# A change to a kernel

A Trainium2 kernel in raw Bass. Each change is traced through the code before it is run; then its result is given, and at the end why.

## The inputs

From the reference program:

~~~python
D_MODEL = 1024
BATCH = 1
SEQ = 256
DEPTH = 2
HEAD_DIM = 64
MOBA_HEADS = 8
MOBA_BLOCK = 256
MOBA_TOPK = 3
SB_HEADS = 8
MLA_HEADS = 8
MLA_Q_LORA = 256
MLA_KV_LORA = 128
MLA_NOPE = 64
MLA_ROPE = 32
MLA_V = 64
MLA_QK = MLA_NOPE + MLA_ROPE
ROPE_THETA = 500000.0
PARTIAL_ROT = HEAD_DIM // 4
Q_BLOCK = 128
D_FF = 2816
N_BRANCH = 3
BRANCH_W = 512
N_SUB = 3
EPS = 1e-6
MOBA_W = MOBA_HEADS * HEAD_DIM
SB_W = SB_HEADS * HEAD_DIM
SPLIT_1 = 3 * MOBA_W
SPLIT_2 = SPLIT_1 + 3 * SB_W
SPLIT_3 = SPLIT_2 + MLA_Q_LORA
SPLIT_4 = SPLIT_3 + MLA_KV_LORA
SPLIT_5 = SPLIT_4 + MLA_ROPE
N_IN = SPLIT_5 + N_BRANCH * D_MODEL
CHUNK = 64
N_MIXERS = 2
N_LAYERS_A = (DEPTH + 1) // 2
N_LAYERS_B = DEPTH // 2
A_HEADS = 8
A_HEAD_DIM = 64
A_V_DIM = 2 * A_HEAD_DIM
T5_BUCKETS = 32
T5_MAX_DIST = 1024
B_HEADS = 16
B_HEAD_DIM = D_MODEL // B_HEADS
LEFT_CHUNKS = 8
BAND = (LEFT_CHUNKS + 1) * CHUNK
MAX_REL = 256
N_EXPERTS = 16
N_GROUPS = 4
E_PER_GROUP = N_EXPERTS // N_GROUPS
TOPK_GROUPS = 1
def setup_inputs(seed=0):
    out = dict(first_inputs(seed))
    for name, value in second_inputs(seed + 1).items():
        if name != "x":
            out[name + "_2"] = value
    return out
def setup_inputs(seed=0):
    import zlib
    import numpy as np
    out = dict(_drawn_inputs(seed))
    spreads = {}
    factors = {'mla_q_norm': 3.23,
     'ada_b_2': 4.241,
     'norm_mix_g_2': 8.0,
     'norm_ffn_g_2': 3.979,
     't5_bias_2': 3.646,
     'a_q_gain_2': 8.0,
     'a_k_gain_2': 8.0,
     'a_lambda_2': 3.836,
     'a_subln_g_2': 8.0,
     'b_q_gain_2': 8.0,
     'b_k_gain_2': 8.0,
     'b_rel_bias_2': 8.0}
    for name, (base, spread) in spreads.items():
        noise = np.random.default_rng([zlib.crc32(name.encode()), seed]).standard_normal(out[name].shape)
        drawn = base * np.exp(spread * noise) if base else spread * noise
        out[name] = __import__('jax').numpy.asarray(drawn.astype(out[name].dtype))
    for name, factor in factors.items():
        out[name] = (out[name] * factor).astype(out[name].dtype)
    return out
~~~

## The kernel

This version passes the check below. Parts that the changes do not touch are left out, as marked.

~~~python
from contextlib import ExitStack
import math
import numpy as np
import concourse.bass as bass
from concourse import mybir
F32 = mybir.dt.float32
F32R = mybir.dt.float32r
ACT = mybir.ActivationFunctionType
ALU = mybir.AluOpType
AX = mybir.AxisListType.X
P = 128
S = 256
# ... lines 13 to 24 left out
EXP, EF = 16, 512
# ... lines 26 to 29 left out
BLK = 256
# ... lines 31 to 37 left out
MOE_BLOCKS = EXP * EF // BLK
# ... lines 39 to 58 left out
def make_plan():
# ... lines 60 to 69 left out
    for l in range(DEPTH):
        k = 3 * DEPTH + 2 * l
        which = "ab"[l]
# ... lines 73 to 76 left out
        steps += [("norm", k + 1), ("route", l), ("ffn", k + 1, MOE_BLOCKS, "moe"), ("resid", k + 1)]
    kinds = ("n", "u", "th", "tf", "hid", "req", "src", "x", "ev", "sc", "pr", "ov", "st", "mg", "sq", "mx", "hn")
# ... lines 79 to 81 left out
    for step in steps:
        plan.append((step, dict(at)))
        kind = step[0]
        uses = {
            "norm": dict(u=4, th=4, tf=4, req=1, src=1),
            "proj": dict(n=2 * step[1], ev=step[1]) if kind == "proj" else None,
            "rope_p": dict(src=1), "rope_m": dict(src=1), "mla_norm": dict(req=1, src=1),
            "mla_T": dict(u=2, th=2, tf=2), "mla_up": dict(n=2, ev=2),
            "qkT": dict(u=4 if "pairs" in step else 8),
            "stick": dict(sc=8, pr=8, ov=8, st=8),
            "merge": dict(n=18, u=6, th=6, mg=6), "out": dict(n=4, u=2, tf=2),
            "resid": dict(x=1, req=1 if step[1:] and isinstance(step[1], int) and step[1] < 6 else 0),
            "head_norm": dict(req=1, src=1, sq=2, hn=1), "out_norm": dict(req=1, src=1, sq=1),
            "diff": dict(sc=16, mx=16, pr=16, u=8, ov=8), "route": dict(u=2, th=1),
        }
        if kind == "ffn":
            nb = step[2]
            used = dict(n=3 * nb, u=nb + 2, th=nb, tf=2, hid=nb)
            if step[3]:
                used.update(u=MOE_TURNS, th=MOE_HIGHS)
# ... lines 102 to 104 left out
        elif kind == "backT":
            used = dict(u=4, th=4, tf=4) if step[1] == "subln" else dict(u=4, th=4)
# ... lines 107 to 112 left out
MOE_TURNS = 2 + 8 + 5 * EXP + MOE_BLOCKS
MOE_HIGHS = 4 * EXP + MOE_BLOCKS
def moe_gather_at(u0, e):
    return u0 if e == 0 else u0 + 6 + 7 * (e - 1)
def moe_scatter_at(u0, g):
    if g == 0:
        return u0 + 5
    if g >= MOE_BLOCKS - 3:
        return u0 + 11 + 7 * (EXP - 2) + g - (MOE_BLOCKS - 3)
# ... lines 122 to 125 left out
def build(nc, wstream, xin, const_in, vec_in, bgate_in, lam_in, rbias_in, t5_in, t5hot_in, rel_in, rw_in, out):
# ... lines 127 to 130 left out
    with ExitStack() as ctx:
# ... lines 132 to 194 left out
        tr_full = sem("tr_full")
        tr_free = sem("tr_free")
        th_ready = sem("th_ready")
# ... lines 198 to 309 left out
        def _(act):
# ... lines 311 to 338 left out
            def take_hi(b, rounds, dst, plain, width=512):
                for r in range(rounds):
                    if plain:
                        act.wait_ge(tr_full, b["u"] + r + 1)
# ... lines 343 to 348 left out
                    act.activation(d, src[:, 0:w], ACT.Copy).then_inc(th_ready, 1)
            def ffn(b, nb):
# ... lines 351 to 359 left out
                def turn_hi(g, u, i=0):
                    act.wait_ge(tr_full, u + 1 + 2 * i)
                    if not isinstance(i, int) or g >= 1:
                        act.wait_ge(pe_used, n0 + 3 * g + 1 - N_ADA + 1 + PARTS + STAGES * i)
                    act.activation(hid_hi, tr[:, u % 2, :], ACT.Copy).then_inc(th_ready, 1)
                def block_(g, i=0):
                    hi(n0 + 3 * g - 1, i)
                    silu(g - 1, i)
                    hi(n0 + 3 * g, i)
                    hi(n0 + 3 * g + 1, i)
                    turn_hi(g - 1, u_of(g - 1), i)
                def u_of(g):
                    return u0 + 2 + g
                for g in range(1, 1 + peeled):
                    block_(g)
                with act.Fori(0, turns) as i:
                    block_(1 + peeled, i)
                    block_(2 + peeled, i)
                silu(nb - 1)
                hi(n0 + 3 * nb - 1)
                turn_hi(nb - 1, u_of(nb - 1))
                ahead(n0 + 3 * nb)
            def moe(b, l):
                n0, g0 = b["n"], b["hid"]
                u0, th_u = b["u"] + 2 + 8, None
                def chunk_of(g):
                    return n0 if g == 0 else n0 + 3 * g - 1
                def silu(g, i=0):
                    act.wait_ge(pe_used, chunk_of(g) + 1 - N_ADA + 1 + PARTS + 12 * i)
                    if not isinstance(i, int) or g >= 2:
                        act.wait_ge(hid_ready, g0 + g - 1 + 4 * i)
                    act.activation(pair[:, 0, g % 2, :], gu[:, g % 2, 0:BLK], ACT.Silu).then_inc(sg_ready, 1)
                def turn_hi(g, u, i=0):
                    act.wait_ge(tr_full, u + 1 + 14 * i)
                    if not isinstance(i, int) or g >= 1:
                        act.wait_ge(pe_used, n0 + 3 * g + 1 - N_ADA + 1 + PARTS + 12 * i)
                    act.activation(hid_hi, tr[:, u % 2, :], ACT.Copy).then_inc(th_ready, 1)
                def gather_hi(e, u, i=0):
                    for r in range(4):
                        act.wait_ge(tr_full, u + r + 1 + 14 * i)
                        dst = hT_hi[:, 2 * r:2 * r + 2, (e % 2) * P:(e % 2 + 1) * P]
                        act.activation(dst, tr[:, (u + r) % 2, 0:2 * P].rearrange("p (k s) -> p k s", k=2),
                                       ACT.Copy).then_inc(th_ready, 1)
                def expert(e, i=0):
                    for g in (2 * e, 2 * e + 1):
                        if g:
                            hi(chunk_of(g), i, 2)
                            silu(g - 1, i)
                            hi(chunk_of(g) + 1, i, 2)
                            hi(chunk_of(g) + 2, i, 2)
                            turn_hi(g - 1, moe_scatter_at(u0, g - 1), i)
                    if not (isinstance(i, int) and e == EXP - 1):
                        gather_hi(e + 1, moe_gather_at(u0, e + 1), i)
                gather_hi(0, u0)
                expert(0)
                with act.Fori(0, (EXP - 2) // 2) as i:
                    expert(1, i)
                    expert(2, i)
                expert(EXP - 1)
                silu(MOE_BLOCKS - 1)
                hi(n0 + 3 * MOE_BLOCKS - 1)
                turn_hi(MOE_BLOCKS - 1, moe_scatter_at(u0, MOE_BLOCKS - 1))
                ahead(n0 + 3 * MOE_BLOCKS)
            def soft(b, heads):
                for a in range(heads):
                    act.wait_ge(m_ready, b["mx"] + a + 1)
                    s = (b["sc"] + a) % 2
                    for q, (lo, w) in enumerate(((0, 128), (128, 256))):
                        ins = act.activation(prob[:, s, lo:lo + w], prob[:, s, lo:lo + w], ACT.Exp,
                                             bias=nmax[:, s, q:q + 1], accum_out=rsum[:, s, q:q + 1])
                    ins.then_inc(p_ready, 1)
            ahead(N_ADA)
            for step, b in plan:
                kind = step[0]
                if kind == "norm":
                    k = step[1]
                    act.wait_ge(x_ready, k) if k else act.wait_ge(mod_ready, 1)
                    squares(b, [(x[:, t, :], D) for t in range(NT)])
                    take_hi(b, 4, hT_hi, False)
                elif kind == "ffn" and not step[3]:
                    ffn(b, step[2])
                elif kind == "ffn":
# ... lines 442 to 448 stand in the diff
                        act.nop().then_inc(th_ready, MOE_HIGHS - MOE_BLOCKS)
                elif kind == "resid" and step[1] < 6:
                    act.wait_ge(pe_used, b["n"] - N_ADA + PARTS)
                    for t in range(NT):
                        ins = act.activation(tok[:, 1, :], acc[:, 2 * t:2 * t + 2, :].rearrange("p a c -> p (a c)"),
                                             ACT.Square, scale=D ** -0.5, accum_out=ss[:, t:t + 1])
                        if t < NT - 1:
                            own(ins)
                    ins.then_inc(rs_req, 1)
                elif kind == "proj":
                    blocks = step[1]
                    def evac(j):
                        act.wait_ge(pe_used, b["n"] + 2 * j + 2 - N_ADA + PARTS)
                        w = 512 if j < 6 else PROJ_W - 6 * 512
                        act.activation(proj[:, :, 512 * j:512 * j + w], acc[:, 2 * (j % 2):2 * (j % 2) + 2, 0:w],
                                       ACT.Copy).then_inc(ev_ready, 1)
                    for j in range(blocks):
                        if j:
                            hi(b["n"] + 2 * j)
                            hi(b["n"] + 2 * j + 1)
                            evac(j - 1)
                    evac(blocks - 1)
                    ahead(b["n"] + 2 * blocks)
                elif kind == "soft":
                    soft(b, 16 if step[1] == "band" else 8)
                elif kind == "diff":
                    soft(b, 16)
                elif kind == "stick":
                    def soften(a):
                        act.wait_ge(s_free, b["sc"] + a + 1)
                        s = a % 2
                        own(act.activation(mixp_of(a), prob[:, s, :], ACT.Abs))
                        own(act.activation(mixp_of(a), mixp_of(a), ACT.Exp, scale=-1.0))
                        act.activation(mixp_of(a), mixp_of(a), ACT.Ln, bias=1.0).then_inc(soft_ready, 1)
                    def mixp_of(a):
                        return tok[:, a % 2, 0:384]
                    def weigh(a):
                        act.wait_ge(arg_ready, b["st"] + a + 1)
                        if a >= 2:
                            act.wait_ge(o_full, b["ov"] + a - 1)
                        act.activation(probT[:, a % 2, :], prob[:, a % 2, :], ACT.Exp).then_inc(p_ready, 1)
                    soften(0)
                    for a in range(NH):
                        if a + 1 < NH:
                            soften(a + 1)
                        weigh(a)
                elif kind == "mla_norm":
                    act.wait_ge(ev_ready, b["ev"])
                    c0 = 6 * 512
                    act.wait_ge(o_full, b["ov"])
                    squares(b, [(proj[:, t, c0 + o:c0 + o + w], w) for o, w in ((0, QL), (QL, KVL)) for t in range(NT)])
                elif kind == "mla_T":
                    take_hi(b, 2, yT_hi, False, (512, 256))
                elif kind == "mla_up":
                    n = b["n"]
                    q_out = acc[:].rearrange("p (t a) c -> p t (a c)", t=NT)
                    act.wait_ge(pe_used, n + 1 - N_ADA + PARTS)
                    act.activation(proj[:, :, MQ:MQ + NH * QK_C], q_out[:, :, 0:NH * QK_C], ACT.Copy).then_inc(ev_ready, 1)
                    act.wait_ge(pe_used, n + 2 - N_ADA + PARTS)
                    for t in range(NT):
                        kv = q_out[:, t, :].rearrange("p (h e) -> p h e", h=NH)
                        act.activation(proj[:, t, MK:MK + 768].rearrange("p (h e) -> p h e", h=NH)[:, :, 0:NOPE],
                                       kv[:, :, 0:NOPE], ACT.Copy)
                        for h in (0, 4):
                            v = proj[:, t, mla_value_col(h):mla_value_col(h) + 4 * HD]
                            ins = act.activation(v.rearrange("p (h e) -> p h e", h=4), kv[:, h:h + 4, NOPE:128], ACT.Copy)
                    ins.then_inc(ev_ready, 1)
                    ahead(n + 2)
                elif kind == "merge":
                    l = step[1]
                    def load_bias(j):
                        if j >= 2:
                            act.wait_ge(z_ready, b["mg"] + j - 1)
                        c = 512 * j
                        act.dma_start(tf[:, j % 2, :], bgate_in[l, c:c + 512].partition_broadcast(P)).then_inc(
                            bg_in[j % 2], 16)
                    act.wait_ge(tr_free, b["u"] + 2)
                    load_bias(0)
                    load_bias(1)
                    def sigmoid(j):
                        act.wait_ge(z_ready, b["mg"] + j + 1)
                        flat = pair[:].rearrange("p a t c -> p (a t c)")
                        act.activation(flat, flat, ACT.Sigmoid).then_inc(e_ready, 1)
                        if j + 2 < 6:
                            load_bias(j + 2)
                    for j in range(6):
# ... lines 535 to 540 left out
                        if j % 2 == 0:
                            for r in range(2):
                                u = b["u"] + j + r
                                act.wait_ge(tr_full, u + 1)
                                d = yT_hi[:, 2 * r:2 * r + 2, :].rearrange("p a s -> p (a s)")
                                act.activation(d, tr[:, u % 2, :], ACT.Copy).then_inc(th_ready, 1)
# ... lines 547 to 564 left out
                elif kind == "route":
                    act.wait_ge(tr_full, b["u"] + 1)
                    act.activation(rt[:, 0, :], tr[:, b["u"] % 2, 0:NT * EXP], ACT.Exp, scale=-1.0).then_inc(th_ready, 1)
        @block.vector
        def _(dve):
# ... lines 570 to 586 left out
            def take_lo(b, rounds, dst_hi, dst_lo, cols=None, width=(512, 512, 512, 512)):
                def rest(r):
                    dve.wait_ge(th_ready, b["th"] + r + 1)
                    w = width[r]
                    src = tf[:, (b["tf"] + r) % 2, 0:w] if cols else tr[:, (b["u"] + r) % 2, 0:w]
                    dve.tensor_tensor(flat(dst_lo[:, 2 * r:2 * r + w // S, :]), src,
                                      flat(dst_hi[:, 2 * r:2 * r + w // S, :]).bitcast(F32),
                                      ALU.subtract).then_inc(tr_free, 1)
                for r in range(rounds):
                    if cols:
                        dve.wait_ge(tr_full, b["u"] + r + 1)
# ... lines 598 to 608 left out
            def gate_row(b, k, u, between=None):
                dve.wait_ge(tr_free, u + 2)
# ... lines 611 to 615 left out
                for r in range(2):
                    dve.wait_ge(tr_full, u + r + 1)
                    dve.tensor_copy(tok[:, 0, r * 512:(r + 1) * 512], tr[:, (u + r) % 2, :]).then_inc(tr_free, 1)
            dve.nop().then_inc(tr_free, 2)
# ... lines 620 to 676 left out
            def ffn(b, k, nb, moe):
                peeled, turns = block_order(nb)
                n0, g0, th0, u0 = b["n"], b["hid"], b["th"], b["u"] + 2
# ... lines 680 to 691 left out
                def turn_lo(g, i=0):
                    dve.wait_ge(th_ready, th0 + g + 1 + 2 * i)
                    dve.tensor_tensor(hid_lo, tr[:, (u0 + g) % 2, :], hid_hi.bitcast(F32),
                                      ALU.subtract).then_inc(tr_free, 1)
# ... lines 696 to 711 left out
            def moe(b, k, l):
                n0, g0, th0 = b["n"], b["hid"], b["th"]
# ... lines 714 to 721 left out
                def th_at(g=None, e=None):
# ... lines 723 to 726 left out
                    if g >= MOE_BLOCKS - 3:
                        return th0 + 9 + 6 * (EXP - 2) + g - (MOE_BLOCKS - 3)
                    return th0 + 9 + 6 * ((g + 1) // 2 - 1) + (g + 1) % 2
                def gather_lo(e, i=0):
                    u = moe_gather_at(u0, e)
                    for r in range(4):
                        dve.wait_ge(th_ready, th_at(e=e) + r + 1 + 12 * i)
                        dst = hT_lo[:, 2 * r:2 * r + 2, (e % 2) * P:(e % 2 + 1) * P]
                        dve.tensor_copy(dst, tr[:, (u + r) % 2, 2 * P:4 * P].rearrange("p (k s) -> p k s", k=2)
                                        ).then_inc(tr_free, 1)
                    dve.wait_ge(tr_full, u + 5 + 14 * i)
                    dve.tensor_copy(pickT[:, e % 2, :], tr[:, (u + 4) % 2, 0:S]).then_inc(tr_free, 1)
                def hidden(g, i=0):
                    dve.wait_ge(sg_ready, g0 + g + 1 + 4 * i)
                    dve.tensor_tensor(pair[:, 1, g % 2, :], pair[:, 0, g % 2, :], gu[:, g % 2, BLK:2 * BLK],
                                      ALU.mult).then_inc(hid_ready, 1)
                def turn_lo(g, i=0):
                    dve.wait_ge(th_ready, th_at(g=g) + 1 + 12 * i)
                    dve.tensor_tensor(hid_lo, tr[:, moe_scatter_at(u0, g) % 2, :], hid_hi.bitcast(F32),
                                      ALU.subtract).then_inc(tr_free, 1)
                def expert(e, i=0):
                    for g in (2 * e, 2 * e + 1):
                        if g:
                            lo(n0 + 3 * g - 1, i, 2)
                            hidden(g - 1, i)
                            lo(n0 + 3 * g, i, 2)
                            if g % 2 and not (isinstance(i, int) and e == EXP - 1):
                                select(e + 1, i)
                            lo(n0 + 3 * g + 1, i, 2)
                            turn_lo(g - 1, i)
                    if not (isinstance(i, int) and e == EXP - 1):
                        gather_lo(e + 1, i)
                gate_row(b, k, b["u"])
                for r in range(8):
                    part, t, half = r // 4, r // 2 % 2, r % 2
                    u = b["u"] + 2 + r
                    dve.wait_ge(tr_full, u + 1)
                    dve.tensor_copy((h_hi, h_lo)[part][:, t, half * 512:(half + 1) * 512],
                                    tr[:, u % 2, :]).then_inc(tr_free, 1)
                select(0)
                gather_lo(0)
                expert(0)
                with dve.Fori(0, (EXP - 2) // 2) as i:
                    expert(1, i)
                    expert(2, i)
                expert(EXP - 1)
                hidden(MOE_BLOCKS - 1)
                lo(n0 + 3 * MOE_BLOCKS - 1)
                turn_lo(MOE_BLOCKS - 1)
                ahead(n0 + 3 * MOE_BLOCKS)
            def soft_max_in(b, a, mask, scale):
                s = a % 2
                dve.wait_ge(s_full, b["sc"] + a + 1)
                dve.scalar_tensor_tensor(prob[:, s, :], gu[:, s, 0:384], scale, cst(mask),
                                         ALU.mult, ALU.add).then_inc(s_free, 1)
                dve.wait_ge(s_free, b["sc"] + a + 1)
                dve.tensor_reduce(nmax[:, s, 0:1], prob[:, s, 0:128], AX, ALU.max, negate=True)
                dve.tensor_reduce(nmax[:, s, 1:2], prob[:, s, 128:384], AX, ALU.max, negate=True).then_inc(m_ready, 1)
            def turn_prob(b, h):
                dve.wait_ge(tr_full, b["u"] + h + 1)
                if h >= 2:
                    dve.wait_ge(o_full, b["ov"] + h - 1)
                dve.tensor_copy(probT[:, h % 2, :], tr[:, (b["u"] + h) % 2, 0:384]).then_inc(tr_free, 1)
            def rotate(x1, x2, cos, sin, w, o1=None, o2=None):
                shape = x1.shape[1:]
                def tmp(i):
                    v = rope_t[:, i, 0:w]
                    return v.rearrange("p (h f) -> p h f", h=shape[0]) if len(shape) == 2 else v
                dve.tensor_tensor(tmp(0), x1, cos, ALU.mult)
                dve.tensor_tensor(tmp(1), x2, sin, ALU.mult)
                dve.tensor_tensor(tmp(2), x1, sin, ALU.mult)
                own(dve.tensor_tensor(tmp(3), x2, cos, ALU.mult))
                dve.tensor_tensor(x1 if o1 is None else o1, tmp(0), tmp(1), ALU.subtract)
                own(dve.tensor_tensor(x2 if o2 is None else o2, tmp(2), tmp(3), ALU.add))
            for step, b in plan:
                kind = step[0]
                if kind == "norm":
                    k = step[1]
                    dve.wait_ge(rs_done, b["req"] + 1)
                    for t in range(NT):
                        ins = dve.tensor_scalar(tok[:, t, :], x[:, t, :], rs[:, t:t + 1], None, ALU.mult)
                    ins.then_inc(src_ready, 1)
                    take_lo(b, 4, hT_hi, hT_lo,
                            lambda c: (mod[:, 3 * k + 1, c:c + 1], mod[:, 3 * k, c:c + 1], ALU.add))
                elif kind == "ffn" and not step[3]:
                    ffn(b, step[1], step[2], False)
                elif kind == "ffn":
# ... lines 814 to 820 stand in the diff
                        dve.nop().then_inc(tr_free, MOE_TURNS - MOE_BLOCKS - 2)
                        dve.nop().then_inc(pick_ready, EXP)
                elif kind == "resid":
                    k = step[1]
                    dve.wait_ge(tr_free, b["u"] + 2)
                    if k < 6:
                        dve.wait_ge(rs_done, b["req"] + 1)
                    else:
                        dve.wait_ge(pe_used, b["n"] - N_ADA + PARTS)
                    for t in range(NT):
                        a = flat(acc[:, 2 * t:2 * t + 2, :])
                        if k < 6:
                            own(dve.scalar_tensor_tensor(tok[:, 1, :], a, rs[:, t:t + 1], tok[:, 0, :],
                                                         ALU.mult, ALU.mult))
                        else:
                            own(dve.tensor_tensor(tok[:, 1, :], a, tok[:, 0, :], ALU.mult))
                        ins = dve.tensor_tensor(x[:, t, :], x[:, t, :], tok[:, 1, :], ALU.add)
                        if t < NT - 1:
                            own(ins)
                    ins.then_inc(x_ready, 1)
                elif kind == "proj":
                    for j in range(2, 2 * step[1]):
                        lo(b["n"] + j)
                elif kind == "rope_p":
                    dve.wait_ge(ev_ready, b["ev"])
                    half = ROT // 2
                    for t in range(NT):
                        heads = proj[:, t, 0:1024].rearrange("p (h e) -> p h e", e=HD)
                        c = CONST["cos_p"][0] + t * half
                        cos = const[:, c:c + half].unsqueeze(1).to_broadcast([P, 16, half])
                        c = CONST["sin_p"][0] + t * half
                        sin = const[:, c:c + half].unsqueeze(1).to_broadcast([P, 16, half])
                        rotate(heads[:, :, 0:half], heads[:, :, half:ROT], cos, sin, 16 * half)
                    dve.nop().then_inc(src_ready, 1)
                elif kind == "rope_m":
                    dve.wait_ge(ev_ready, b["ev"])
                    half = ROPE // 2
                    for t in range(NT):
                        c, s_ = CONST["cos_m"][0] + t * half, CONST["sin_m"][0] + t * half
                        kr = proj[:, t, PROJ_W - ROPE:PROJ_W]
                        rotate(kr[:, 0:half], kr[:, half:ROPE], const[:, c:c + half], const[:, s_:s_ + half], half)
                        cos = const[:, c:c + half].unsqueeze(1).to_broadcast([P, NH, half])
                        sin = const[:, s_:s_ + half].unsqueeze(1).to_broadcast([P, NH, half])
                        q = proj[:, t, MQ:MQ + 768].rearrange("p (h e) -> p h e", h=NH)
                        rotate(q[:, :, NOPE:NOPE + half], q[:, :, NOPE + half:QK_C], cos, sin, NH * half)
                        km = proj[:, t, MK:MK + 768].rearrange("p (h e) -> p h e", h=NH)
                        own(dve.tensor_copy(km[:, :, NOPE:QK_C], kr.unsqueeze(1).to_broadcast([P, NH, ROPE])))
                    dve.nop().then_inc(src_ready, 1)
                elif kind == "qkT":
                    rounds = 4 if step[1] == "pairs" else 8
                    rows = QK_C if step[1] == "mla" else P
                    for r in range(rounds):
                        u = b["u"] + r
                        dve.wait_ge(tr_full, u + 1)
                        dst, src = flat(qk[0:rows, 2 * r:2 * r + 2, :]), tr[0:rows, u % 2, :]
                        if step[1] != "wide":
                            dve.tensor_copy(dst, src).then_inc(tr_free, 1)
                        elif r < 4:
                            dve.tensor_scalar(dst, src, col(step[4] + "_q", 0), HD ** -0.5,
                                              ALU.mult, ALU.mult).then_inc(tr_free, 1)
                        else:
                            dve.tensor_scalar(dst, src, col(step[4] + "_k", 0), None, ALU.mult).then_inc(tr_free, 1)
                    if step[2] != 1536:
                        ahead(b["n"])
                elif kind == "soft":
                    which = step[1]
                    heads, mask, scale, out_col = {
                        "moba": (NH, "causal", HD ** -0.5, Y_COL[0]), "mla": (NH, "causal", QK_C ** -0.5, Y_COL[2]),
                        "band": (16, "chunked", 1.0, 0)}[which]
                    inv_at = {}
                    def emit_out(h):
                        s = h % 2
                        dve.wait_ge(o_full, b["ov"] + h + 1)
                        dve.wait_ge(dve_up, inv_at[h])
                        for q in range(NT):
                            ins = dve.tensor_scalar(proj[:, q, out_col + h * HD:out_col + (h + 1) * HD],
                                                    acc[:, s, q * P:q * P + HD], rinv[:, s, q:q + 1], None, ALU.mult)
                        ins.then_inc(o_free, 1)
                    soft_max_in(b, 0, mask, scale)
                    for h in range(heads):
                        if h + 1 < heads:
                            soft_max_in(b, h + 1, mask, scale)
                        turn_prob(b, h)
# ... lines 904 to 980 left out
                elif kind == "merge":
# ... lines 982 to 994 left out
                    for j in range(6):
# ... lines 996 to 1001 left out
                        if j % 2 == 0:
                            for r in range(2):
                                dve.wait_ge(th_ready, b["th"] + j + r + 1)
                                dve.tensor_tensor(flat(yT_lo[:, 2 * r:2 * r + 2, :]), tr[:, (b["u"] + j + r) % 2, :],
                                                  flat(yT_hi[:, 2 * r:2 * r + 2, :]).bitcast(F32),
                                                  ALU.subtract).then_inc(tr_free, 1)
# ... lines 1008 to 1047 left out
                elif kind == "route":
# ... lines 1049 to 1056 left out
                    dve.wait_ge(th_ready, b["th"] + 1)
                    dve.tensor_scalar(sc, sc, 1.0, None, ALU.add).then_inc(tr_free, 1)
                    dve.wait_ge(tr_free, b["u"] + 1 + 2)
# ... lines 1060 to 1097 left out
                    dve.wait_ge(tr_full, u + 1)
# ... lines 1099 to 1101 left out
                    dve.tensor_scalar(rank_f, rank_f, -1.0, None, ALU.add).then_inc(tr_free, 1)
                    dve.tensor_copy(fullest_i[:], fullest[:]).then_inc(count_ready, 1)
        @block.tensor
        def _(pe):
# ... lines 1106 to 1131 left out
            def turn(u, srcs, i=0, per=0):
                pe.wait_ge(tr_free, u + 1 + per * i)
# ... lines 1134 to 1136 left out
                ins.then_inc(tr_full, 1)
            def gate_row(b, u):
                for r in range(2):
                    pe.wait_ge(tf_ready, b["tf"] + r + 1)
                    pe.wait_ge(tr_free, u + r + 1)
                    pe.matmul(tr[:, (u + r) % 2, :], ones, tf[:, (b["tf"] + r) % 2, :], start=True,
                              stop=True).then_inc(tr_full, 1)
            def ffn(b, nb):
# ... lines 1145 to 1154 left out
                def down(n, g, first=False, last=False, i=0):
                    pe.wait_ge(tr_free, u0 + g + 1 + 2 + 2 * i)
# ... lines 1157 to 1163 left out
                pe.wait_ge(tr_free, b["u"] + 2)
# ... lines 1165 to 1174 left out
            def moe(b, l):
                n0, g0 = b["n"], b["hid"]
                u0 = b["u"] + 2 + 8
                def gather(e, i=0):
                    u = moe_gather_at(u0, e)
                    pe.wait_ge(pick_ready, l * EXP + e + 1 + 2 * i)
                    for r in range(4):
                        pe.wait_ge(tr_free, u + r + 1 + 14 * i)
# ... lines 1183 to 1188 left out
                        ins.then_inc(tr_full, 1)
                    turn(u + 4, [pickg[:, e % 2, t, :] for t in range(NT)], i, 14)
                def up(g, half, i=0):
                    e, n = g // 2, (n0 if g == 0 else n0 + 3 * g - 1) + half
                    if half == 0:
                        pe.wait_ge(tr_free, moe_gather_at(u0, e) + 4 + 1 + 2 + 14 * i)
                        if not isinstance(i, int) or g >= 2:
                            pe.wait_ge(hid_ready, g0 + g - 1 + 4 * i)
                    pe.wait_ge(chunk_ready, n + 1 + 12 * i)
                    slots = slice((e % 2) * P, (e % 2 + 1) * P)
                    for k in range(4):
                        c = slice(k * 512, (k + 1) * 512)
                        ins = mm3(gu[:, g % 2, :], hT_hi[:, 4 * half + k, slots], hT_lo[:, 4 * half + k, slots],
                                  w_hi[:, n % PARTS, c], w_lo[:, n % PARTS, c], half == 0 and k == 0, half == 1 and k == 3)
                    ins.then_inc(pe_used, 1)
                def scatter(g, i=0):
                    u = moe_scatter_at(u0, g)
                    pe.wait_ge(hid_ready, g0 + g + 1 + 4 * i)
                    pe.wait_ge(tr_free, u + 1 + 14 * i)
                    for k in range(2):
                        ins = pe.matmul(tr[:, u % 2, k * S:(k + 1) * S], pair[:, 1, g % 2, k * P:(k + 1) * P],
                                        pickT[:, (g // 2) % 2, :], start=True, stop=True)
                    ins.then_inc(tr_full, 1)
                def expert(e, i=0):
                    for g in (2 * e, 2 * e + 1):
                        up(g, 0, i)
                        if g:
                            scatter(g - 1, i)
                        up(g, 1, i)
                        if g % 2 and not (isinstance(i, int) and e == EXP - 1):
                            gather(e + 1, i)
                        if g:
                            down_after(g - 1, i)
                def down_after(g, i):
                    pe.wait_ge(tr_free, moe_scatter_at(u0, g) + 1 + 2 + 14 * i)
                    rows(n0 + 3 * g + 4, lambda k, t: tuple(v[:, (2 * k + t) * P:(2 * k + t + 1) * P] for v in (hid_hi, hid_lo)),
                         isinstance(i, int) and g == 0, False, i, 2)
                gate_row(b, b["u"])
                for r in range(8):
                    part, t, half = r // 4, r // 2 % 2, r % 2
                    src = (hT_hi, hT_lo)[part]
                    turn(b["u"] + 2 + r, [src[:, 4 * half + k, t * P:(t + 1) * P].bitcast(F32) for k in range(4)])
                gather(0)
                expert(0)
                with pe.Fori(0, (EXP - 2) // 2) as i:
                    expert(1, i)
                    expert(2, i)
                expert(EXP - 1)
                scatter(MOE_BLOCKS - 1)
                pe.wait_ge(tr_free, moe_scatter_at(u0, MOE_BLOCKS - 1) + 1 + 2)
                rows(n0 + 3 * MOE_BLOCKS - 1,
                     lambda k, t: tuple(v[:, (2 * k + t) * P:(2 * k + t + 1) * P] for v in (hid_hi, hid_lo)), False, True)
            def small_mm(dst, lhs, rhs, start=True, stop=True):
                return pe.matmul(dst, lhs, rhs, start=start, stop=stop, skip_group_check=True)
            def value_mm(b, h, pT, v, width):
                if h >= 2:
                    pe.wait_ge(o_free, b["ov"] + h - 1)
                o = acc[:, h % 2, :]
                small_mm(o[:, 0:width], pT[:, 0:128], v(0))
                small_mm(o[:, P:P + width], pT[:, 128:256], v(0), True, False)
                small_mm(o[:, P:P + width], pT[:, 256:384], v(1), False, True).then_inc(o_full, 1)
            pe.nop().then_inc(pe_used, PARTS)
            pe.nop().then_inc(ada_sum, 2)
            pe.wait_ge(ld, 16 * 8)
            pe.matmul(tr[0:8, 0, :], t5[:], t5hot, start=True, stop=True).then_inc(t5_mm, 1)
            with pe.Fori(0, NVEC // 6) as i:
                for q in range(6):
                    pe.wait_ge(chunk_ready, 24 * i + 4 * q + 4)
                    if q == 0:
                        pe.wait_ge(ada_out, i + 1)
                    for j in range(KT):
                        ins = pe.matmul(acc[:, 0, q * KT + j:q * KT + j + 1], tok[:, q % 2, j * P:(j + 1) * P],
                                        ones[:, 0:1], start=True, stop=True)
                    ins.then_inc(ada_sum, 1)
            pe.wait_ge(t5_sb, 1)
            for step, b in plan:
                kind = step[0]
                if kind == "norm":
                    pe.wait_ge(src_ready, b["src"] + 1)
                    for r in range(4):
                        turn(b["u"] + r, [tok[:, t, (2 * r + k) * P:(2 * r + k + 1) * P] for k in range(2) for t in range(NT)])
                elif kind == "ffn" and not step[3]:
                    ffn(b, step[2])
                elif kind == "ffn":
# ... lines 1273 to 1279 stand in the diff
                        pe.nop().then_inc(tr_full, MOE_TURNS - MOE_BLOCKS - 2)
                elif kind == "proj":
                    pe.wait_ge(tr_free, b["u"] + 2)
                    for j in range(step[1]):
                        if j >= 2:
                            pe.wait_ge(ev_ready, b["ev"] + j - 1)
                        w = 512 if j < 6 else PROJ_W - 6 * 512
                        for half in range(2):
                            columns(b["n"] + 2 * j + half, lambda t: acc[:, 2 * (j % 2) + t, 0:w], 4 * half, 4,
                                    half == 0, half == 1, w)
                elif kind == "qkT":
                    pe.wait_ge(src_ready, b["src"])
                    pe.wait_ge(ev_ready, b["ev"])
                    _, how, q0, k0, _ = step
                    w = QK_C if how == "mla" else P
                    nq = 4 if how == "pairs" else 8
                    cols = [q0 + w * j for j in range(nq)] + [k0 + w * j for j in range(nq)]
                    for r in range(nq):
                        turn(b["u"] + r, [proj[:, t, c:c + w] for c in cols[2 * r:2 * r + 2] for t in range(NT)])
                elif kind in ("soft", "diff", "stick"):
                    which = step[1] if kind == "soft" else kind
                    heads = {"band": 16, "diff": 16}.get(which, NH)
                    nq = 4 if which in ("moba", "stick") else 8
                    def head(a):
                        if which == "mla":
                            return qk[0:QK_C, a, :], qk[0:QK_C, nq + a, :]
                        p = slice(HD * (a % 2), HD * (a % 2) + HD)
                        return qk[p, a // 2, :], qk[p, nq + a // 2, :]
                    def scores(a):
                        q, k = head(a)
                        s = gu[:, a % 2, :]
                        biased = which in ("band", "diff")
                        if a == 0:
                            pe.wait_ge(tr_free, b["u"] + 2)
                        if a >= 2:
                            pe.wait_ge(s_free, b["sc"] + a - 1)
                        if which == "band" or (which == "diff" and a % 2 == 0):
                            h = a if which == "band" else a // 2
                            before = (4 if which == "band" else 0) + h // 2 + 1
                            pe.wait_ge(bias_ld[h % 2], 32 * before)
                        for qt, (o, w) in enumerate(((0, 128), (128, 256))):
                            ins = small_mm(s[:, o:o + w], q[:, qt * P:(qt + 1) * P], k[:, 0:w], True, not biased)
                            if biased:
                                h = a if which == "band" else a // 2
                                ins = small_mm(s[:, o:o + w], flip, bias_in[:, h % 2, o:o + w], False, True)
                        ins.then_inc(s_full, 1)
                    def scores_T(a):
                        q, k = head(a)
                        s = gu[:, a % 2, :]
                        if a == 0:
                            pe.wait_ge(tr_free, b["u"] + 2)
                        if a >= 2:
                            pe.wait_ge(s_free, b["sc"] + a - 1)
                        small_mm(s[:, 0:256], k[:, 0:P], q[:, 0:S])
                        small_mm(s[:, 256:384], k[:, P:S], q[:, P:S]).then_inc(s_full, 1)
                    def values(c0, width):
                        return lambda h: (lambda kt: proj[:, kt, c0 + h * width:c0 + (h + 1) * width])
                    if which == "stick":
                        v = values(2560, HD)
                        def suffix(a):
                            sp = tok[:, a % 2, 0:384]
                            c = acc[:, 2 + a % 2, :]
                            pe.wait_ge(sp_ready, b["st"] + a + 1)
                            if a >= 2:
                                pe.wait_ge(arg_ready, b["st"] + a - 1)
                            small_mm(c[:, 256:384], tri, sp[:, 256:384])
                            small_mm(c[:, 0:256], tri, sp[:, 0:256], True, False)
                            small_mm(c[:, 128:256], ones, sp[:, 256:384], False, True).then_inc(c_full, 1)
                        def stick_out(a):
                            pe.wait_ge(p_ready, b["pr"] + a + 1)
                            value_mm(b, a, probT[:, a % 2, :], v(a), HD)
                        scores_T(0)
                        for a in range(NH):
                            if a + 1 < NH:
                                scores_T(a + 1)
                            suffix(a)
                            if a:
                                stick_out(a - 1)
                        stick_out(NH - 1)
                    else:
                        v = {"moba": values(1024, HD), "mla": lambda h: (lambda kt: proj[:, kt, mla_value_col(h):mla_value_col(h) + HD]), "band": values(2048, HD),
                             "diff": values(2048, 128)}[which]
                        width = 128 if which == "diff" else HD
                        def finish(h):
# ... lines 1364 to 1371 left out
                            pe.wait_ge(tr_free, b["u"] + h + 1 + 2)
# ... lines 1373 to 1392 left out
                elif kind == "mla_up":
                    n = b["n"]
                    pe.wait_ge(tr_free, b["u"] + 2)
# ... lines 1396 to 1415 left out
                elif kind == "merge":
                    pe.wait_ge(o_free, b["ov"])
                    for j in range(6):
# ... lines 1419 to 1429 left out
                        pe.wait_ge(tr_free, b["u"] + 2 * (j // 2 + 1) + 2)
# ... lines 1431 to 1438 left out
                elif kind == "out":
                    pe.wait_ge(tr_free, b["u"] + 2)
# ... lines 1441 to 1445 left out
                elif kind == "route":
                    pe.wait_ge(rw_ready, 1)
                    pe.wait_ge(tr_free, b["u"] + 2)
# ... lines 1449 to 1453 left out
                    ins.then_inc(tr_full, 1)
                    l = step[1]
                    pe.wait_ge(sent_ready, l + 1)
                    pe.wait_ge(tr_free, b["u"] + 2)
# ... lines 1458 to 1463 left out
                    ins.then_inc(tr_full, 1)
# ... lines 1465 to 1542 left out
    for l, which in enumerate("ab"):
# ... lines 1544 to 1587 left out
~~~

## The check

Each version is built for the chip and then run in the instruction-level simulator with its race detector on. The run must end, and the outputs must be finite and agree with the reference within bounds. A version can fail by a data race, a semaphore race, a deadlock, NaN or inf, wrong values, a read of memory that it has not written, or a refusal by the build. The simulator fills memory that was never written with NaN and refuses most reads of bytes that still belong to an earlier tile. The race detector takes semaphore waits and drains, with what follows from them, as order. Queue order serves between TensorE's matmuls and transposes, except in the row-tile case below; on another engine it does not order a compute instruction's write after an earlier compute instruction's read, whatever the distance. It also counts as data races, when nothing orders them, two engines on one PSUM bank and 32-partition quadrant, reads included; two matmuls from different row tiles of one tiling mode into one bank and quadrant; and two Pool instructions in which different Q7 cores both read or both write the same 16 partitions, the cores being counted from each operand's start partition. A wait on an engine's compute instruction covers its earlier compute instructions. Most reads of SBUF or PSUM bytes last written under another tensor's name are refused, padding included.

## Change 1, to the kernel above

~~~diff
--- before.py
+++ after.py
@@ -442,7 +442,7 @@
                     l = (step[1] - 3 * DEPTH) // 2
                     act.wait_ge(count_ready, l + 1)
                     most = act.value_load(fullest_i[0:1, 0:1], min_val=0, max_val=S)
-                    with act.If(most <= P):
+                    with act.If(most <= 0):
                         moe(b, l)
                     with act.Else():
                         ffn(b, step[2])
@@ -814,7 +814,7 @@
                     l = (step[1] - 3 * DEPTH) // 2
                     dve.wait_ge(count_ready, l + 1)
                     most = dve.value_load(fullest_i[0:1, 0:1], min_val=0, max_val=S)
-                    with dve.If(most <= P):
+                    with dve.If(most <= 0):
                         moe(b, step[1], l)
                     with dve.Else():
                         ffn(b, step[1], step[2], True)
@@ -1273,7 +1273,7 @@
                     l = (step[1] - 3 * DEPTH) // 2
                     pe.wait_ge(count_ready, l + 1)
                     most = pe.value_load(fullest_i[0:1, 0:1], min_val=0, max_val=S)
-                    with pe.If(most <= P):
+                    with pe.If(most <= 0):
                         moe(b, l)
                     with pe.Else():
                         ffn(b, step[2])
~~~

### Trace

1. The hunks.
- Hunk 1, ACT: `act.If(most <= P)` becomes `most <= 0`. It selects `moe(b, l)` or `ffn(b, step[2])`, touching `th_ready`, `sg_ready`, `hT_hi` and `hid_hi`.
- Hunk 2, DVE: the same test. It touches `tr_free`, `hid_ready`, `pick_ready`, `hid_lo` and `pickT`.
- Hunk 3, PE: the same test. It touches `tr_full`, `pe_used`, and PSUM `tr`, `gu` and `acc`. No shape or tensor changes.

2. Can the engines split? All three read `fullest_i[0:1, 0:1]` after `wait_ge(count_ready, l + 1)`. The route step ends `dve.tensor_copy(fullest_i[:], fullest[:]).then_inc(count_ready, 1)`. The value is the same for all, and the three tests stay the same. The load range is 0..256, so 0 is an ordinary compare value. By its name it is the count of the fullest expert; with 256 routed tokens it is positive, so every engine takes Else in both layers.

3. What does Else compute? DVE calls `ffn(b, step[1], step[2], True)`, the dense form over `MOE_BLOCKS` = 16*512/256 = 32 blocks, with a flag for expert weighting. The weighting lines are left out. Dense evaluation of all experts with zero weights for unrouted ones gives the same sum, and it has no capacity of 128 slots. The change removes a capacity-limited path and forces the one without that limit.

4. Do the turn counts agree? `MOE_TURNS` = 2+8+80+32 = 122. Dense PE makes 2 gate rows and 32 turns, 34 in all, then adds 122-32-2 = 88 to `tr_full`: 122. DVE adds the same 88 to `tr_free`: 122. The next plan index is `b["u"]`+122. The last dense turn is `b["u"]`+33, and the next index has the opposite parity to it; slots stay alternating. This closes.

5. Do the high counts agree? `MOE_HIGHS` = 64+32 = 96. Dense ACT makes 32 increments of `th_ready`, g=0..31, and the nop adds 64: 96. `pick_ready` gets `EXP` = 16 from the DVE nop, matching `l * EXP`. The plan holds `hid=nb` = 32 and `n=3*nb` = 96 chunks for both branches; the `gate_row` takes 2 of `tf` either way.

6. The dense loops on ACT. First trip g=1: `hi` of n0+2, silu(0), `hi` of n0+3 and n0+4, turn_hi(0), awaiting `tr_full` past index u0+2. In the loop, two blocks advance turns by 2 (`+ 2 * i`) and chunks by `STAGES`, 6 for two blocks. DVE waits `th0 + g + 1 + 2 * i` before reading `hid_hi`. PE waits `u0 + g + 1 + 2 + 2 * i` before the down product. The last, g=31, follows outside: silu(31), `hi` n0+95, turn_hi(31). Chunks end at n0+96, as in the sparse form.

7. Could the bulk nops be early? The Trainium skill's PSUM page warns that a nop's increment is not a completion signal. ACT: could +64 release DVE's turn_lo(31), which waits th0+32, before turn_hi(31) writes `hid_hi`? Between them stands `ahead(n0 + 3 * nb)`, in the first of the two layers converting the next two chunks, n0+96 and n0+97. If `PARTS` is 2, n0+97 reuses the slot of n0+95, the last down product, so its wait follows turn_hi(31), turn_lo(31) and the product. `PARTS` and the body of `ahead` are left out; this cannot be proved from the printed lines, nor is a race shown.

8. The DVE nop has the same question: +88 on `tr_free` could meet PE's wait for turn_lo(31). The end of DVE `ffn` is left out; the sparse form there ends in `ahead(n0 + 3 * MOE_BLOCKS)`, whose input comes from ACT's conversion, so the reasoning of step 7 carries over. On PE, the last down waits for turn_lo(31), which waited for turn_hi(31), which waited for `tr_full`; so PE's +88 comes after every dense reader of `tr_full`. That one closes.

9. Are data missing after Else? `h_hi`, `h_lo` and `pickT` are written in `moe` and read there by gather and scatter. Dense reads `hT_hi` and `hT_lo`, written by the norm step before routing. `acc` is started by the dense down with its `first` argument. The residual on DVE waits `tr_free` for `b["u"] + 2`, reached only with all 122, and `pe_used` for all chunks, so `acc` is complete.

10. Is a wait on `pick_ready` left without its increment? PE's `gather` alone among the printed lines waits on it, and it is skipped in both layers. Lines of the other engines are left out; the weight stream has the same 96 chunks in both branches.

11. Weighing. No fault follows from the printed lines. The riskiest place is the bulk nop after the last dense block; the evidence for order is the preceding `ahead(n0 + 3 * nb)`, with a residual doubt over `PARTS`. The hidden weighting inside dense `ffn` is the other doubt. The forecast is that the fallback runs in both layers and gives agreeing values.

Verdict before the run: it passes the check (chance of passing: 82 in 100).

### Result

The version failed with a semaphore race.

~~~text
SemaphoreRace: DVE (I-5451) waits for semaphore $111 th_ready >= 137, which can be met by Activation (I-1945) (incremented it to 137) and also by Activation (I-1952) (incremented it to 201): on hardware the wait may pass after either.
~~~

## Trying a fix

DVE waits for `th_ready` >= 137. One ACT increment brings the count to 137 and a later one to 201. The difference is 64, exactly `MOE_HIGHS - MOE_BLOCKS`, so 201 is the bulk nop and 137 is the increment of `turn_hi(31)`, awaited by `turn_lo(31)` as `th0 + 32`. Step 7 asked this question and left it open: `ahead` supplies no order here. The nop can add its 64 before that activation completes. The three `most <= 0` tests expose it by selecting Else. A repair must put the nop after the counted increments; an ACT wait for `b["th"] + MOE_BLOCKS` does so without touching the totals. The DVE nop on `tr_free` has the same form: `turn_lo(31)` reaches `b["u"] + MOE_BLOCKS + 4`, which PE awaits. The PE nop already follows that wait.

~~~diff
--- before.py
+++ after.py
@@ -447,4 +447,5 @@
                     with act.Else():
                         ffn(b, step[2])
+                        act.wait_ge(th_ready, b["th"] + MOE_BLOCKS)
                         act.nop().then_inc(th_ready, MOE_HIGHS - MOE_BLOCKS)
                 elif kind == "resid" and step[1] < 6:
@@ -819,4 +820,5 @@
                     with dve.Else():
                         ffn(b, step[1], step[2], True)
+                        dve.wait_ge(tr_free, b["u"] + MOE_BLOCKS + 4)
                         dve.nop().then_inc(tr_free, MOE_TURNS - MOE_BLOCKS - 2)
                         dve.nop().then_inc(pick_ready, EXP)
~~~

Both nops now follow every increment that a dense wait counts, so neither can stand in for the last turn. The DVE total is 2 initial, 2 gate rows and 32 turns beyond `b["u"]`, hence 36; the ACT total is 32 beyond `b["th"]`. Each wait needs only work already issued, so no deadlock should follow. The remaining risk is a fault in the left-out dense lines, such as the expert weighting, that the first message hid. Chance of passing: 84 in 100.

The patched version passed the check.

The run confirms that the semaphore race is gone and the forced dense branch passes in both layers; the patched version was not run on a chip. The ACT wait cures the fault and keeps the whole change. It gives up issuing the bulk increment while the last activation is in flight. The DVE wait was not tested alone, so its need is unproven. That PE's nop is already ordered rests partly on the left-out call of `down`.

## Why change 1 failed

An increment that a wait did not count, but that could meet the wait in place of one it counted, is safe only when ordered after that wait or after the increments it counted. The Trainium skill's PSUM page says that a nop's increment is no completion signal, so on a chip DVE could subtract a `hid_hi` not yet fully written. Before the change `most <= P` evidently chose `moe`, so these nops were skipped.

The trace in hindsight. Step 7 went wrong. It asked the right question and cited the right warning, then leaned on "If `PARTS` is 2" to let `ahead(n0 + 3 * nb)` supply the order. Neither the value nor the waits of `ahead` was established, and the result shows that they did not order the nop. With no printed wait on `th_ready` between the last `turn_hi` and the nop, this should have been ranked as an open race.

Step 8 carried the same unproved order over to the DVE nop on `tr_free`, so that reasoning does not stand, though no run showed a race there. Its argument for PE's own nop is not refuted. Step 11 then named `ahead` as evidence and forecast a pass. The totals in steps 4 and 5 hold, but equal totals say nothing about when a bulk increment lands.

To carry over. When a change makes a previously skipped branch run, check each bulk catch-up increment on a nop: it has to be ordered after the real increments that a wait counts, for instance by its engine's own wait for the last of them, or after every wait that the bulk could satisfy.
